# A change to a kernel

A Trainium2 kernel in raw Bass. Each change is traced through the code before it is run; then its result is given, and at the end why.

## The inputs

From the reference program:

~~~python
D_MODEL = 1024
BATCH = 1
SEQ = 1024
DEPTH = 2
GRID_W = 64
CTX_LEN = 256
CHUNK = 128
A_HEADS = 4
A_HEAD_DIM = 128
A_W = A_HEADS * A_HEAD_DIM
B_GROUPS = 4
B_GROUP_DIM = 128
B_W = B_GROUPS * B_GROUP_DIM
AB_IN = 3 * A_W + 2 * B_W
AB_OUT = A_W + B_W
C_HEADS = 16
C_KV_HEADS = 4
C_GROUP = C_HEADS // C_KV_HEADS
C_HEAD_DIM = 64
C_Q_W = C_HEADS * C_HEAD_DIM
C_KV_W = C_KV_HEADS * C_HEAD_DIM
C_IN = 2 * C_Q_W + 2 * C_KV_W
WINDOW = 128
Q_BLOCK = 128
ROPE_BASE = 10000.0
NORM_EPS = 1e-6
NEG_INF = -1e30
N_EVEN = (DEPTH + 1) // 2
N_ODD = DEPTH // 2
DEPTH_2 = 1
D_MIX = D_MODEL
ATTN_WIDTH = D_MIX // 2
HEAD_DIM = 64
N_HEADS = ATTN_WIDTH // HEAD_DIM
CONV_WIDTH = D_MIX - ATTN_WIDTH
CONV_GROUPS = CONV_WIDTH // HEAD_DIM
CONV_K = 31
D_IN = 3 * ATTN_WIDTH + N_HEADS + 2 * CONV_WIDTH
D_FF = int(math.ceil((8 * D_MODEL / 3) / 256) * 256)
N_MOD = 6
EPS = 1e-6
_drawn_inputs = setup_inputs
def setup_inputs(seed=0):
    out = dict(first_inputs(seed))
    for name, value in second_inputs(seed + 1).items():
        if name != "x":
            out[name + "_2"] = value
    return out
def setup_inputs(seed=0):
    import zlib
    import numpy as np
    out = dict(_drawn_inputs(seed))
    spreads = {}
    factors = {'ctx': 4.029,
     'norm_g': 7.674,
     'ada_b': 2.875,
     'v_norm_g': 8.0,
     'spatial_b': 8.0,
     'sink_logit': 8.0,
     'final_g': 2.745,
     'conv_b_2': 40.727,
     'conv_ln_g_2': 16.024,
     'conv_ln_b_2': 64.0,
     'mix_pre_g_2': 3.199,
     'mix_post_g_2': 10.475,
     'ffn_pre_g_2': 3.107,
     'ffn_post_g_2': 12.303,
     'ada_b_2': 3.614}
    for name, (base, spread) in spreads.items():
        noise = np.random.default_rng([zlib.crc32(name.encode()), seed]).standard_normal(out[name].shape)
        drawn = base * np.exp(spread * noise) if base else spread * noise
        out[name] = __import__('jax').numpy.asarray(drawn.astype(out[name].dtype))
    for name, factor in factors.items():
        out[name] = (out[name] * factor).astype(out[name].dtype)
    return out
~~~

## The kernel

This version passes the check below. Parts that the changes do not touch are left out, as marked.

~~~python
import math
from contextlib import ExitStack
import numpy as np
import concourse.bass as bass
from concourse import mybir
F32 = mybir.dt.float32
F32R = mybir.dt.float32r
ALU = mybir.AluOpType
ACT = mybir.ActivationFunctionType
AX = mybir.AxisListType
P = 128
D = 1024
KT = D // P
T = 1024
C = 256
HALF = 512
NB_T = T // P
EPS = 1e-6
NEG = -1e30
# ... lines 20 to 49 left out
def shape_tables():
# ... lines 51 to 55 left out
        both = np.concatenate([np.cos(ang) * s, -np.sin(ang) * s], axis=1)
# ... lines 57 to 60 left out
    both = np.concatenate([np.cos(ang) * s, -np.sin(ang) * s], axis=1)
# ... lines 62 to 71 left out
    left = np.where(m >= q, 0.0, -NEG)
# ... lines 73 to 81 left out
def plan():
# ... lines 83 to 87 left out
        tl.append(dict(kind=kind, name=name, layer=layer, group=group, part=part, ws=ws, kts=kts,
                       mid=mid, last=last, h=h, **kw))
# ... lines 90 to 92 left out
        tl.append(dict(kind=kind, name=name, **kw))
    def ada_beside(*vs):
        return [(v, k, x, slot("raw", ("ada", v, k, x), None)) for v in vs for k in range(KT) for x in range(2)]
    def adav(v, n, first=KT):
# ... lines 97 to 200 left out
    def ada_pool(v, half):
        tiles = [(v, k, x, slot("raw", ("ada", v, k, x), None)) for k in range(4 * half, 4 * half + 4) for x in range(2)]
# ... lines 203 to 319 left out
    def hidden(ch, p, w, last=True, **kw):
        lin(("fi", ch, p), "fi", ch, p, w, last=last, **kw)
    def hidden_out(ch, p, w, last=True, gs=(0, 1)):
# ... lines 323 to 340 left out
    def ada_half(half):
        tiles = [(11, k, x, slot("raw", ("ada", 11, k, x), None)) for k in range(4 * half, 4 * half + 4) for x in range(2)]
# ... lines 343 to 396 left out
def program(nc, a, marks, old):
    TL, SLOTS = plan()
    ctx = ExitStack()
    with ctx:
        slab = ctx.enter_context(nc.sbuf_tensor("slab", [P, 227328 // 4], F32))
        base = [None]
        def at(name, shape, dt, off):
            return nc.alloc_sbuf_tensor_at(name, [P] + shape, dt, offset=BASE + off)
        BASE = 1152
        HREG, WREG, XREG = 0, 81920, 122880
        MREG = 163840
        HXH, HXL = at("HXH", [KT, T], F32R, HREG), at("HXL", [KT, T], F32R, HREG + 32768)
        HCH, HCL = at("HCH", [KT, C], F32R, HREG + 65536), at("HCL", [KT, C], F32R, HREG + 73728)
# ... lines 410 to 435 left out
        IDF, IDR, ONF = small("IDF", [P]), small("IDR", [P], F32R), small("ONF", [P])
        MOD = small("MOD", [12, 2, KT])
        MX, SU, RC = ([small(f"{n}{b}", [4]) for b in range(2)] for n in ("MX", "SU", "RC"))
# ... lines 439 to 445 left out
        EX = o[0]
# ... lines 447 to 469 left out
        KS, VS = at("KS", [4, T + C], F32R, XREG), at("VS", [10, 4, P], F32R, XREG + 20480)
# ... lines 471 to 474 left out
        PB = [at(f"PB{b}", [4, 642], F32, HREG + 16384 + 10272 * b) for b in range(2)]
        PTH, PTL = at("PTH", [5, HALF], F32R, HREG + 36928), at("PTL", [5, HALF], F32R, HREG + 47168)
# ... lines 477 to 482 stand in the diff
        CSUM, CRST = at("CSUM", [T], F32, M), at("CRST", [T], F32, M + 4096)
        CSQ = [at(f"CSQ{b}", [T], F32, M + 8192 + 4096 * b) for b in range(2)]
# ... lines 485 to 510 left out
        PS = ctx.enter_context(nc.psum_tensor("PS", [P, 8, HALF], F32))
# ... lines 512 to 524 left out
        def did(semaphore, *names, by=1):
            counts[semaphore.name] = counts.get(semaphore.name, 0) + by
            for n in names:
                marks[n] = (semaphore, counts[semaphore.name])
        def so_far(semaphore):
            return counts[semaphore.name]
        def upto(*name):
            return of(*name)[1]
        def of(*name):
            name = name[0] if len(name) == 1 else name
            if not old:
                return products_done, 1
            s, v = old[name]
            return semaphores[s.name], v
# ... lines 539 to 542 left out
        products_done, scalar_done = sem("products_done"), sem("scalar_done")
        vector_done, gpsimd_done = sem("vector_done"), sem("gpsimd_done")
# ... lines 545 to 561 left out
        rq_loaded, g_loaded, ot_stored, nb_loaded = (
            [sem(f"{n}{b}") for b in range(2)]
            for n in ("rq_loaded", "g_loaded", "ot_stored", "nb_loaded"))
        HOME = {e["name"]: e["home"] for e in TL if e.get("home")}
# ... lines 566 to 625 left out
        PV_LAG, OTT_AT, OTA_AT = {"c": 3, "f": 2}, {"c": 11, "f": 13}, {"c": 13, "f": 14}
        PT_RING = {"c": 5, "f": 8}
        def spread(which):
            steps = 32 if which == "c" else 16
            tiles = {}
            for z in range(steps):
                n = tcount(z + 1, which) - tcount(z, which)
                for x, u in enumerate(AT[which][n]):
                    tiles.setdefault(4 * z + u, []).append((z, x))
# ... lines 635 to 640 stand in the diff
            return max(TB[which][z, x] for x in range(tile_count(z, which)))
        def weights_of(z, i4):
            return (PB2E, PB2O)[z % 2][z // 2 % 2][i4]
        def step_at(u, at, steps):
            z = (u - at) // 4
            return z if (u - at) % 4 == 0 and 0 <= z < steps else None
# ... lines 647 to 686 left out
        cur, only = 0, None
# ... lines 688 to 728 left out
        def bank(name, b, n=HALF, p0=0, p1=P):
# ... lines 730 to 754 left out
        def x_rows(part, tb, n=1):
# ... lines 756 to 773 left out
        CO_STARTS = (131, 132)
# ... lines 775 to 779 left out
        def store_out(queue, part, tb, x, g=slice(0, 2)):
# ... lines 781 to 786 left out
        def _(sp):
            with nc.allow_non_contiguous_dma(reason="small parameters"):
                sp.dma_start(IDF[:, :], a["t_ident"]).then_inc(rows_loaded, 16)
# ... lines 790 to 824 left out
            def load_q(b):
                kv, hf = b // 2, b % 2
                if b < 2:
                    for j in range(4):
                        sp.wait_ge(q_stored[j], upto("qst", ("q", 1, "h1"), j))
                if b == 1:
                    sp.wait_ge(products_done, upto("job", ("g", 1, "h1")))
                if b >= 2:
                    sp.wait_ge(products_done, upto("sc", "c", 16 * (b - 1) - 1))
                for x in range(2):
                    for half in range(2):
                        src = QXD[x][64 * half:64 * half + 64, 2 * kv:2 * kv + 2, hf * HALF:(hf + 1) * HALF]
                        for o_ in (slice(0, 64), slice(64, P)):
                            sp.dma_start(QS[b % 2][x][o_, half:4:2, :].bitcast(F32), src).then_inc(rq_loaded[b % 2], 16)
                            did(rq_loaded[b % 2], ("rql", b), by=16)
# ... lines 840 to 846 stand in the diff
                    sp.wait_ge(vector_done, upto("XW", 1))
                    sp.wait_ge(products_done, upto("job", ("g", 1, "h1")))
                sp.dma_start(GT[b % 2][:, :, :],
                             GD[:, 2 * kv:2 * kv + 2, hf * HALF:(hf + 1) * HALF]).then_inc(g_loaded[b % 2], 16)
                did(g_loaded[b % 2], ("gl", b), by=16)
            def load_qk(hd):
# ... lines 853 to 861 left out
                for dst, src in ((QH2, QHD), (QL2, QLD), (KS2, None)):
                    for o_, kd in ((slice(0, 64), KHD), (slice(64, P), KLD)):
                        sp.dma_start(dst[b][o_, :].bitcast(F32), (kd if src is None else src)[own_, p_, :]).then_inc(qk_loaded[b], 16)
                        did(qk_loaded[b], ("qkl", hd), by=16)
            def load_nb(hd):
                if hd >= 2:
                    sp.wait_ge(vector_done, upto("mx", "f", 4 * (2 * (hd - 2) + 1) + 3))
# ... lines 869 to 898 left out
            def load_rows(n):
                if n == 1:
                    sp.wait_ge(products_done, upto("sc", "c", 111))
                else:
                    sp.wait_ge(vector_done, upto("mx", "f", 55))
                for pair in range(4 if n == 1 else 2):
                    if n == 1:
                        sp.wait_ge(ot_stored[0], upto("ost", "c", 2 * pair))
                    elif pair == 0:
                        sp.wait_ge(ot_stored[0], upto("ost", "f", 0))
                        sp.wait_ge(ot_stored[1], upto("ost", "f", 1))
                    else:
                        sp.wait_ge(ot_stored[0], upto("ost", "f", 2))
                        sp.wait_ge(ot_stored[1], upto("ost", "f", 3, 0))
# ... lines 913 to 934 stand in the diff
                if f == 8:
                    store_v()
# ... lines 937 to 944 left out
                    load_rows(2)
# ... lines 946 to 1010 left out
        def _(pool):
            g = nc.gpsimd
            def split(n):
                r, m = RPOS[n], HALF
                pool.wait_ge(raw_loaded[r], upto("raw", n))
                if SLOTS[n][1][:2] == ("b2", "f"):
# ... lines 1017 to 1019 left out
                    g.tensor_tensor(WFL[:, :], RAW[:, r, 0:8 * KT], WFH[:, :].bitcast(F32), ALU.subtract).then_inc(gpsimd_done, 1)
# ... lines 1021 to 1042 left out
                g.tensor_tensor(WL[:, sw, 0:m], raw_of(n)[:, 0:m], WH[:, sw, 0:m].bitcast(F32), ALU.subtract).then_inc(gpsimd_done, 1)
# ... lines 1044 to 1060 left out
            def ada_tile(v, k, x, n):
                acc, cond = ada_acc(v, None, x)[:, :], CS[:, k, 2:3] if v >= 6 else CS[:, k, 0:1]
                pool.wait_ge(raw_loaded[RPOS[n]], upto("raw", n))
                if k == 0:
                    g.tensor_scalar(acc, raw_of(n), cond, 0.0, ALU.mult, ALU.add).then_inc(gpsimd_done, 1)
                else:
                    pool.wait_ge(gpsimd_done, so_far(gpsimd_done))
                    tmp = ATMP[1 if v < 8 else 0 if v < 11 else 2][:, :]
                    g.tensor_scalar(tmp, raw_of(n), cond, 0.0, ALU.mult, ALU.add).then_inc(gpsimd_done, 1)
                    did(gpsimd_done, ("ada_product", v, k, x))
                    pool.wait_ge(gpsimd_done, upto("ada_product", v, k, x))
                    g.tensor_tensor(acc, tmp, acc, ALU.add).then_inc(gpsimd_done, 1)
                did(gpsimd_done, ("ada_acc", v, None, k, x), ("rawfree", n))
            def page_weights(e):
# ... lines 1075 to 1083 left out
                def low(pg, i):
# ... lines 1085 to 1088 left out
                    g.tensor_tensor(WL[:, unit_slot(u), :], src, WH[:, unit_slot(u), :].bitcast(F32), ALU.subtract).then_inc(gpsimd_done, 1)
# ... lines 1090 to 1115 left out
            for e in TL:
# ... lines 1117 to 1146 left out
                ahead = [x["ws"][-1] for x in TL[:TL.index(e)] if x.get("ws")]
# ... lines 1148 to 1153 left out
                left = list(e["ada"])
                if left:
                    done[0] = left[-1][-1] + 1
                if e["kind"] == "attc":
                    pool.wait_ge(products_done, upto("job", ("adac", 5, 1)))
                    pool.wait_ge(vector_done, upto("kr", ("q", 1, "h1"), 3))
                    pool.wait_ge(products_done, upto("job", ("g", 1, "h1")))
# ... lines 1161 to 1176 stand in the diff
                            n = (4 * (s % 2) + i4 + 1) * P
                            pool.wait_ge(vector_done, upto("rc", "f", 4 * s + i4))
                            x = weights_of(s, i4)[:, :]
                            g.tensor_scalar(x, x, RC[s % 2][:, i4:i4 + 1], 1.0, ALU.mult, ALU.mult).then_inc(gpsimd_done, 1)
                            did(gpsimd_done, ("P", "f", s, i4))
                            if left and i4 in (0, 3):
                                ada_tile(*left.pop(0))
            split_until(len(SLOTS))
        @block.tensor
        def _(pe):
            mm = nc.tensor.matmul
            def three(out, wh, wl, xh, xl, first, last, group=True):
                kw = {} if group else {"skip_group_check": True}
                mm(out, wh, xh, start=first, stop=False, **kw)
                mm(out, wh, xl, start=False, stop=False, **kw)
                return mm(out, wl, xh, start=False, stop=last, **kw)
            def stat(name, n, part):
# ... lines 1194 to 1198 left out
                mm(bank(name, 0, w), ONF[:, :], sum_of(n, part)[:, 0:w], start=True, stop=True).then_inc(products_done, 1)
                did(products_done, ("job", name))
                if n == 2:
# ... lines 1202 to 1204 left out
                    mm(bank(name, 1, w), EPSM[:, :], SUM2[part][:, 0:w], start=False, stop=True).then_inc(products_done, 1)
# ... lines 1206 to 1315 left out
            for e in TL:
# ... lines 1317 to 1477 left out
                elif kind == "dft":
                    for x, r in enumerate((e["odd"], e["odd"] + 2)):
                        for q in range(2):
                            for i in range(2):
# ... lines 1482 to 1485 left out
                                for cs in range(2):
                                    w_ = slice(cs * 256, cs * 256 + 256)
# ... lines 1488 to 1495 left out
                elif kind == "dftc":
                    pe.wait_ge(vector_done, upto("AB", 9))
                    hc = [x[:, :, :].rearrange("p k c -> p (k c)") for x in (HCH, HCL)]
                    for kt in range(2):
                        n = e["ws"][kt]
                        pe.wait_ge(gpsimd_done, upto("w", n))
                        for cs in range(2):
                            w_ = slice(cs * 256, cs * 256 + 256)
# ... lines 1504 to 1518 left out
                elif kind == "yrows":
                    ch, half = e["ch"], e["half"]
                    off = PARTS[part][0] + half * 256
                    for k in range(KT):
                        pe.wait_ge(vector_done, upto("yadd", ch - 1, k // 4, part))
                        for t2 in range(2):
                            mm(bank(name, 2 * t2 + k // 4)[:, (k % 4) * P:(k % 4 + 1) * P],
                               Y[:, k, off + t2 * P:off + (t2 + 1) * P], IDF[:, :], is_transpose=True, start=k % 4 == 0, stop=False, skip_group_check=True)
                    for t2 in range(2):
# ... lines 1528 to 1536 left out
                        did(products_done, ("rows", part, 2 * half + t2), ("job", name),
                            *[("used", n) for w_ in e["wout"] for n in w_ if half + t2 == 2])
                elif kind == "attc":
# ... lines 1540 to 1545 stand in the diff
                            pe.wait_ge(*of("free", prev[name][1]))
                        if s < 32:
                            kv, i = s // 8, s % 8
# ... lines 1549 to 1554 stand in the diff
                            p0 = 1 if i in (0, 7) else 0
                            b0 = i - 1 if i > 0 else 0
                            nblk = 3 - p0
                            A_ = PS[:, sb, (1 + p0) * P:HALF]
                            kx = KS[:, kv, b0 * P:(b0 + nblk) * P]
                            mm(A_, qh, kx, start=True, stop=False, skip_group_check=True)
                            mm(A_, ql, kx, start=False, stop=True, skip_group_check=True)
                            B_ = PS[:, sb + 1, 0:256]
                            mm(B_, qh, KS[:, kv, T:T + C], start=True, stop=False)
                            ins = mm(B_, ql, KS[:, kv, T:T + C], start=False, stop=True)
                            hd = kv * 4 + h
                            if i == 0 or (h < 2 and i in (1, 7)):
                                sink = (PS[:, sb, p0 * P + 127:p0 * P + 128] if h < 2 else PS[:, sb + 1, 256:257])
# ... lines 1568 to 1591 stand in the diff
                            did(products_done, ("tr", "c", tb))
# ... lines 1593 to 1600 stand in the diff
                    for u in range(max(tiles) + PV_LAG["f"] + 1):
                        s, i4 = u // 4, u % 4
                        if u == 6:
                            conv_sums(("cvar", "x"), 2)
                        if u == min(tiles) + PV_LAG["f"]:
                            pe.wait_ge(*of("free", prev[name][1]))
                        if s < 16:
# ... lines 1608 to 1613 left out
                            else:
                                pe.wait_ge(vector_done, upto("mx", "f", u - 2))
                            pe.wait_ge(qk_loaded[hd % 2], upto("qkl", hd))
                            q = slice(i * P, (i + 1) * P)
                            for b in range(G + 1):
                                w_ = min(n - b * HALF, HALF)
# ... lines 1620 to 1628 left out
                        for z, j in tiles.get(u - PV_LAG["f"], []):
                            tb, hd, G = TB["f"][z, j], z // 2, z % 2
                            c0 = max(0, j - 4 * G) * P
                            last = j == 4 * G + 3
# ... lines 1633 to 1636 left out
                            pe.wait_ge(vector_done, upto("ptl", "f", tb))
                            mm(PS[:, 6 + z % 2, c0:HALF], VS2[hd % 2][:, j, :], PT2H[:, tb % PT_RING["f"], c0:HALF],
                               start=j == 0, stop=False, skip_group_check=True)
                            mm(PS[:, 6 + z % 2, c0:HALF], VS2[hd % 2][:, j, :], PT2L[:, tb % PT_RING["f"], c0:HALF],
                               start=False, stop=last, skip_group_check=True).then_inc(products_done, 1)
                            did(products_done, ("pvt", "f", tb), *([("pv", "f", z)] if last else []))
                        for z, j in tiles.get(u, []):
                            tb = TB["f"][z, j]
                            if tb >= 2:
                                pe.wait_ge(vector_done, upto("ptl", "f", tb - 2))
# ... lines 1647 to 1652 left out
                        if u in WO_STARTS:
                            if u == 71:
                                pe.wait_ge(vector_done, upto("mx", "f", 63))
                            lin_step(next(x for x in TL if x["name"] == ("wo", 0, "h0")), *WO_STARTS[u])
        @block.scalar
        def _(act):
            A = nc.scalar.activation
            stg, outn = [0], []
            def high_q(name, j):
                act.wait_ge(vector_done, upto("kr", name, j))
                at_ = QLINS.index(name)
# ... lines 1664 to 1672 left out
                act.dma_start(QXD[x][:, group * 4 + j, off:off + w], SQ[x][j][:, :].bitcast(F32)).then_inc(q_stored[j], 16)
                did(q_stored[j], ("qst", name, j), by=16)
# ... lines 1675 to 1680 stand in the diff
                did(scalar_done, ("pth", "c", tb))
            def weights_high2(z, j):
                tb, c0 = TB["f"][z, j], max(0, j - 4 * (z % 2)) * P
                act.wait_ge(products_done, upto("tr", "f", tb))
                if tb >= PT_RING["f"]:
                    act.wait_ge(products_done, upto("pvt", "f", tb - PT_RING["f"]))
                A(PT2H[:, tb % PT_RING["f"], c0:HALF], PS[:, 4 + tb % 2, c0:HALF], ACT.Copy).then_inc(scalar_done, 1)
                did(scalar_done, ("pth", "f", tb))
            def pv_act(z):
                act.wait_ge(products_done, upto("pv", "c", z))
                if z:
                    act.wait_ge(vector_done, upto("ota", z - 1))
# ... lines 1693 to 1712 left out
            def conv_square(j):
                act.wait_ge(vector_done, upto("cc", j))
                if j >= 2:
                    act.wait_ge(vector_done, upto("csqr", 1))
# ... lines 1717 to 1723 stand in the diff
                did(ot_stored[b % 2], ("ost", "c", b), by=16)
            def store_low(name):
# ... lines 1726 to 1732 left out
            def split_home(group, off, j, lo):
                if group == "v2":
                    return VSD[off + j * P:off + (j + 1) * P, :, lo, :]
                return {"q2": (QHD, QLD), "k2": (KHD, KLD)}[group][lo][:, j, off:off + HALF]
# ... lines 1737 to 1749 left out
            for e in TL:
# ... lines 1751 to 1754 left out
                if kind == "params":
# ... lines 1756 to 1773 left out
                    A(IDR[:, :], IDF[:, :], ACT.Copy).then_inc(scalar_done, 1)
# ... lines 1775 to 1798 left out
                elif kind == "sum":
                    n = e["n"]
                    w = PARTS[part][1]
                    for i, k in enumerate(e.get("ks", range(KT))):
# ... lines 1803 to 1813 left out
                        first = name in HOME and k == 0
                        A(sum_of(n, part)[:, 0:w] if first else tm(name, i, w), src, ACT.Square).then_inc(scalar_done, 1)
# ... lines 1816 to 2146 left out
                elif kind in ("abfetch", "abload"):
# ... lines 2148 to 2165 left out
                    hh = HXH[:, n, :] if n < 8 else HCH[:, 4 * (n - 8):4 * (n - 7), :].rearrange("p k c -> p (k c)")
# ... lines 2167 to 2286 left out
                elif kind == "attc":
                    tiles = spread("c")
                    for u in range(4 * 31 + OTT_AT["c"] + 1):
# ... lines 2290 to 2297 left out
                        if s < 32:
                            i = s % 8
                            lo = (128 if i in (0, 7) else 0) + h // 2
                            x = PB[s % 2][:, h, lo:641 + h // 2]
                            act.wait_ge(vector_done, upto("mx", "c", u))
                            A(x, x, ACT.Exp, scale=-1.0, bias=MX[s % 2][:, h:h + 1],
                              accum_out=SU[s % 2][:, h:h + 1]).then_inc(scalar_done, 1)
# ... lines 2305 to 2310 left out
                elif kind == "attf":
                    tiles = spread("f")
                    for u in range(4 * 15 + OTT_AT["f"] + 1):
# ... lines 2314 to 2323 left out
                        if s < 16:
                            n = (4 * (s % 2) + i4 + 1) * P
                            x = weights_of(s, i4)[:, :]
                            act.wait_ge(vector_done, upto("mx", "f", u))
                            A(x, x, ACT.Exp, scale=-1.0, bias=MX[s % 2][:, i4:i4 + 1],
                              accum_out=SU[s % 2][:, i4:i4 + 1]).then_inc(scalar_done, 1)
# ... lines 2330 to 2355 left out
        def _(dve):
            v = nc.vector
            def rope(name, j, off, w, dst=None):
# ... lines 2359 to 2371 left out
                v.tensor_tensor(x if dst is None else dst, x, y, ALU.add).then_inc(vector_done, 1)
                did(vector_done, ("kr", name, j), ("tm", (name, 2 * j + 1)), *([("tm", (name, 2 * j))] if dst is not None else []))
            def low_q(name, j):
                dve.wait_ge(scalar_done, upto("sq", name, j, 0))
                v.tensor_tensor(SQ[1][j][:, :], RX[j][:, :], SQ[0][j][:, :].bitcast(F32), ALU.subtract).then_inc(vector_done, 1)
                did(vector_done, ("sq", name, j, 1))
            def pv_dve(z):
# ... lines 2379 to 2383 left out
                o_ = OT[b % 2][:, :, i * P:(i + 1) * P]
                v.tensor_tensor(o_[0:64], src[0:64, 0, :, :], OTT[0:64, :, :], ALU.add).then_inc(vector_done, 1)
# ... lines 2386 to 2393 stand in the diff
                    dve.wait_ge(g_loaded[b % 2], upto("gl", b))
                    v.tensor_tensor(OT[b % 2][:, :, :], OT[b % 2][:, :, :], GT[b % 2][:, :, :], ALU.mult).then_inc(vector_done, 1)
                    did(vector_done, ("og", b))
# ... lines 2397 to 2411 left out
            def low_rows(n, part, ks):
                b = 0 if part == "h0" else 1
                for k in ks:
                    if part == "h0" and n == 1:
                        dve.wait_ge(gpsimd_done, upto("ada_acc", 10, None, KT - 1, 1))
                        if k == 1:
                            dve.wait_ge(products_done, upto("pvt", "c", TB["c"][31, 1]))
                        if k > 1:
                            dve.wait_ge(products_done, upto("pv", "c", 31))
                    if part == "h0" and n == 2:
                        if k >= 4:
                            dve.wait_ge(products_done, upto("tr", "f", TB["f"][15, {7: 4, 6: 6, 5: 7, 4: 7}[k]]))
# ... lines 2424 to 2426 left out
                    v.tensor_tensor(hs(part, k, 1), rows_of(n, part, k), hs(part, k, 0).bitcast(F32), ALU.subtract).then_inc(vector_done, 1)
# ... lines 2428 to 2430 left out
            for e in TL:
# ... lines 2432 to 2450 left out
                elif kind == "small":
                    dve.wait_ge(scalar_done, upto("swh"))
                    dve.wait_ge(scalar_done, upto("smallh"))
                    v.tensor_tensor(SWL[:, :, :].rearrange("p h q -> p (h q)"), bank(name, 0),
                                        SWH[:, :, :].rearrange("p h q -> p (h q)").bitcast(F32), ALU.subtract).then_inc(vector_done, 1)
                    did(vector_done, ("free", name))
                    v.tensor_tensor(CHL[:, :], CHRAW[:, :], CHH[:, :].bitcast(F32), ALU.subtract).then_inc(vector_done, 1)
                    did(vector_done, "small_split")
                elif kind == "adav":
                    vv, n = e["v"], e["n"]
                    for k in e["ks"]:
                        for x in range(2):
                            w_ = e["ws"][k]
                            dve.wait_ge(raw_loaded[RPOS[w_]], upto("raw", w_))
# ... lines 2465 to 2533 left out
                elif kind in ("stat", "statpost"):
# ... lines 2535 to 2538 left out
                    v.reciprocal(rstd_of(n, part, w), r_[:, 0:w]).then_inc(vector_done, 1)
                    did(vector_done, ("rstd", n, part))
                    dve.wait_ge(vector_done, so_far(vector_done))
                elif kind == "apply":
# ... lines 2543 to 2552 left out
                    def lo(i):
                        k = ks[i]
                        dve.wait_ge(scalar_done, upto("hi", n, part, k))
                        v.scalar_tensor_tensor(hs(part, k, 1), tm(name, i, w), shift(n, part, k), hs(part, k, 0).bitcast(F32),
                                               ALU.add, ALU.subtract).then_inc(vector_done, 1)
# ... lines 2558 to 2568 left out
                elif kind == "xw":
                    dve.wait_ge(scalar_done, upto("sq1", 2, part))
                    v.reciprocal(R1[part][:, :], R1[part][:, :]).then_inc(vector_done, 1)
# ... lines 2572 to 2579 left out
                elif kind in ("lin", "tok", "kv"):
# ... lines 2581 to 2584 left out
                    elif layer == "ab" and group == "xb" and part == "h1":
# ... lines 2586 to 2591 left out
                        v.tensor_tensor(x0, x0, x1, ALU.subtract).then_inc(vector_done, 1)
# ... lines 2593 to 2761 left out
                elif kind == "abload":
                    n = e["a"]
                    hl = HXL[:, n, :] if n < 8 else HCL[:, 4 * (n - 8):4 * (n - 7), :].rearrange("p k c -> p (k c)")
                    hh = HXH[:, n, :] if n < 8 else HCH[:, 4 * (n - 8):4 * (n - 7), :].rearrange("p k c -> p (k c)")
# ... lines 2766 to 2833 left out
                elif kind == "pages":
# ... lines 2835 to 2845 left out
                    def hidden_low(pg, p):
# ... lines 2847 to 2850 left out
                        v.tensor_tensor(AHL[:, x, c0:c0 + HALF], tm(name, t), AHH[:, x, c0:c0 + HALF].bitcast(F32),
                                        ALU.subtract).then_inc(vector_done, 1)
# ... lines 2853 to 2900 left out
                elif kind == "yrows":
                    for t2 in range(2):
# ... lines 2903 to 2915 left out
                        v.reciprocal(r, r).then_inc(vector_done, 1)
# ... lines 2917 to 2986 left out
                elif kind == "flog":
                    FA, FB, FC = (x[0:8, :] for x in FL)
                    dve.wait_ge(scalar_done, upto("fln"))
                    v.tensor_tensor(FC, FC, FB, ALU.subtract).then_inc(vector_done, 1)
# ... lines 2991 to 2996 left out
                elif kind == "cmean":
                    dve.wait_ge(scalar_done, upto("cmu"))
                    for j in range(4):
                        v.tensor_tensor(CA[:, j, :], CA[:, j, :], CRST[:, :], ALU.subtract).then_inc(vector_done, 1)
# ... lines 3001 to 3012 left out
                elif kind == "attc":
                    dve.wait_ge(masks_loaded, upto("masksm"))
                    tiles = spread("c")
# ... lines 3016 to 3025 stand in the diff
                            low(z, ti)
                        z = step_at(u, OTA_AT["c"], 32)
                        if z is not None:
                            pv_dve(z)
                        if s < 32:
                            i = s % 8
                            lo, x = (128 if i in (0, 7) else 0), h // 2
                            mask = {0: MK0, 7: MK7}.get(i, MKM)
                            src = PS[:, 2 * (u % 2):2 * (u % 2) + 2, :].rearrange("p b n -> p (b n)")[:, 127 + lo + x:768 + x]
                            dve.wait_ge(products_done, upto("sc", "c", u))
                            if s >= 2:
                                dve.wait_ge(products_done, upto("tr", "c", last_tile(s - 2, "c")))
                            v.tensor_tensor_reduce(out=PB[s % 2][:, h, lo + x:641 + x], in0=src, in1=mask[:, x:641 - lo + x],
# ... lines 3039 to 3051 stand in the diff
                            low_rows(1, "h0", CO_LOW[u])
                elif kind == "attf":
                    tiles = spread("f")
                    def low2(z, j):
                        tb, c0 = TB["f"][z, j], max(0, j - 4 * (z % 2)) * P
                        w_ = tb % PT_RING["f"]
# ... lines 3058 to 3061 left out
                        dve.wait_ge(scalar_done, upto("pth", "f", tb))
                        v.tensor_tensor(PT2L[:, w_, c0:HALF], PS[:, 4 + tb % 2, c0:HALF],
                                        PT2H[:, w_, c0:HALF].bitcast(F32), ALU.subtract).then_inc(vector_done, 1)
                        did(vector_done, ("ptl", "f", tb))
                    for u in range(4 * 15 + OTA_AT["f"] + 1):
# ... lines 3067 to 3081 left out
                        if 1 <= u <= 64:
                            y, b, hh = u - 1, (u - 1) // 4 % 2, (u - 1) % 4
                            dve.wait_ge(scalar_done, upto("exp", "f", y))
                            if y >= 8:
                                dve.wait_ge(gpsimd_done, upto("P", "f", y // 4 - 2, hh))
                            v.reciprocal(RC[b][:, hh:hh + 1], SU[b][:, hh:hh + 1]).then_inc(vector_done, 1)
# ... lines 3088 to 3097 left out
                        if u in CONV_TAIL[0:4]:
                            x = CRST[:, CONV_TAIL.index(u) * 256:(CONV_TAIL.index(u) + 1) * 256]
                            v.reciprocal(x, x).then_inc(vector_done, 1)
# ... lines 3101 to 3128 left out
~~~

## The check

Each version is built for the chip and then run in the instruction-level simulator with its race detector on. The run must end, and the outputs must be finite and agree with the reference within bounds. A version can fail by a data race, a semaphore race, a deadlock, NaN or inf, wrong values, a read of memory that it has not written, or a refusal by the build. The simulator fills memory that was never written with NaN and refuses most reads of bytes that still belong to an earlier tile.

## Change 1, to the kernel above

~~~diff
--- before.py
+++ after.py
@@ -477,6 +477,8 @@
         OT = [at(f"OT{b}", [2, HALF], F32, M + 8192 + 4096 * b) for b in range(2)]
         GT = [at(f"GT{b}", [2, HALF], F32, M + 16384 + 4096 * b) for b in range(2)]
         OTT = at("OTT", [2, P], F32, M + 24576)
+        PTF = [at(f"PTF{b}", [HALF], F32, EX + 4096 + 2048 * b) for b in range(4)]
+        RCB = [at(f"RCB{b}", [4, 64], F32, EX + 12288 + 1024 * b) for b in range(2)]
         MKM, MK0, MK7 = at("MKM", [642], F32, M + 25600), at("MK0", [514], F32, M + 28192), at("MK7", [514], F32, M + 30272)
         SINK = at("SINK", [16], F32, M + 32352)
         U = at("U", [4, T + TAPS - 1], F32, M)
@@ -635,6 +637,23 @@
             return tiles
         TILES = {w: [x for u, xs in sorted(spread(w).items()) for x in xs] for w in "cf"}
         TB = {w: {x: n for n, x in enumerate(TILES[w])} for w in "cf"}
+        POOL_C = (0,)
+        C_LAG = {x: 4 if x[1] in POOL_C else PV_LAG["c"] for x in TILES["c"]}
+        SPREAD_C, PRODUCTS_C = spread("c"), {}
+        for u0, xs_ in sorted(SPREAD_C.items()):
+            for x in xs_:
+                PRODUCTS_C.setdefault(u0 + C_LAG[x], []).append(x)
+        FIRST_C, LAST_C = {}, {}
+        for u0 in sorted(PRODUCTS_C):
+            for x in PRODUCTS_C[u0]:
+                FIRST_C.setdefault(x[0], x)
+                LAST_C[x[0]] = x
+        ADA_AT = [u0 for u0 in range(4, 124) if u0 % 4 == 0 or (u0 % 4 == 3 and u0 // 4 % 5 < 3)][:48]
+        GATE_AT = 15
+        SCALES = {}
+        for z in range(32):
+            for r in range(2):
+                SCALES[{30: 128, 31: 130}.get(z, 4 * z + 10) + r] = (z, r)
         def tile_count(z, which):
             return tcount(z + 1, which) - tcount(z, which)
         def last_tile(z, which):
@@ -840,7 +859,7 @@
             def load_g(b):
                 kv, hf = b // 2, b % 2
                 if b >= 2:
-                    sp.wait_ge(vector_done, upto("og", b - 2))
+                    sp.wait_ge(*of("og", b - 2))
                 else:
                     for j in range(3):
                         sp.wait_ge(*of("tm", (("g", 1, "h1"), 1 + j)))
@@ -913,22 +932,27 @@
                     sp.dma_start(LR[0][:, 2 * pair:2 * pair + 2, :],
                                  OD[:, 2 * pair:2 * pair + 2, 0:HALF]).then_inc(rows_back[pair], 16)
                     did(rows_back[pair], ("lr", n, "h0", pair), by=16)
+            ATT_LOADS = {}
+            for b in range(2, 8):
+                c = next((x for x in range(4, 48) if ADA_AT[x - 4] >= 16 * b - 14), 48)
+                ATT_LOADS.setdefault(c, []).append(b)
             def beside(n):
                 c, f = n - first_ada(8), n - first_wo
                 if n == RSLOTS:
                     load_small()
                 if c == -8:
                     load_q(0)
-                if 0 <= c <= 48 and c % 8 == 0:
-                    if c // 8 < 6:
-                        load_g(c // 8)
-                    else:
-                        load_q(7)
-                        load_g(6)
-                        load_g(7)
-                        load_rows(1)
-                if 0 <= c < 48 and c % 8 == 4:
-                    load_q(c // 8 + 1)
+                if c == 0:
+                    load_g(0)
+                    load_g(1)
+                if c == 4:
+                    load_q(1)
+                for b in range(2, 8):
+                    if c in ATT_LOADS and b in ATT_LOADS[c]:
+                        load_g(b)
+                        load_q(b)
+                if c == 48:
+                    load_rows(1)
                 if f == 0:
                     load_qk(0)
                     load_nb(0)
@@ -1161,16 +1185,42 @@
                 else:
                     pool.wait_ge(cum_stored, upto("cumst"))
                 if e["kind"] == "attc":
-                    for s in range(32):
-                        i = s % 8
-                        lo = 129 if i in (0, 7) else 1
-                        for h in range(4):
-                            pool.wait_ge(vector_done, upto("rc", "c", 4 * s + h))
-                            x = PB[s % 2][:, h, lo:641]
-                            g.tensor_scalar(x, x, RC[s % 2][:, h:h + 1], 1.0, ALU.mult, ALU.mult).then_inc(gpsimd_done, 1)
-                            did(gpsimd_done, ("P", "c", s, h))
-                            if left and s + h and h in (3, 0):
-                                ada_tile(*left.pop(0))
+                    def split_tile(z, ti):
+                        tb = TB["c"][z, ti]
+                        w_ = tb % PT_RING["c"]
+                        pool.wait_ge(scalar_done, upto("ptf", z, ti))
+                        if tb >= PT_RING["c"]:
+                            pool.wait_ge(products_done, upto("pvt", "c", tb - PT_RING["c"]))
+                        g.tensor_scalar(PTH[:, w_, :], PTF[z % 4][:, :], 1.0, 0.0, ALU.mult, ALU.add).then_inc(gpsimd_done, 1)
+                        did(gpsimd_done, ("pth", "c", tb))
+                        pool.wait_ge(gpsimd_done, upto("pth", "c", tb))
+                        g.tensor_tensor(PTL[:, w_, :], PTF[z % 4][:, :], PTH[:, w_, :].bitcast(F32), ALU.subtract).then_inc(gpsimd_done, 1)
+                        did(gpsimd_done, ("ptl", "c", tb), ("ptf_free", z))
+                    def spread_reciprocals(z):
+                        pool.wait_ge(vector_done, upto("rc", "c", z))
+                        if z >= 2:
+                            pool.wait_ge(products_done, upto("rb", z - 2, 1))
+                        g.tensor_scalar(RCB[z % 2][:, :, :], RC[z % 2][:, :].unsqueeze(2).broadcast_to([P, 4, 64]), 1.0, 1.0,
+                                        ALU.mult, ALU.mult).then_inc(gpsimd_done, 1)
+                        did(gpsimd_done, ("rcb", z))
+                    for u in range(4 * 31 + 9):
+                        z = step_at(u, 5, 32)
+                        if z is not None:
+                            spread_reciprocals(z)
+                        for z, ti in SPREAD_C.get(u - 1, []):
+                            if ti in POOL_C:
+                                split_tile(z, ti)
+                        z = step_at(u, GATE_AT, 32)
+                        if z is not None and z % 4 == 3:
+                            b = z // 4
+                            pool.wait_ge(vector_done, upto("ota", z))
+                            pool.wait_ge(vector_done, upto("gr", z, 1))
+                            g.tensor_tensor(OT[b % 2][:, :, :], OT[b % 2][:, :, :], GT[b % 2][:, :, :], ALU.mult).then_inc(gpsimd_done, 1)
+                            did(gpsimd_done, ("og", b))
+                        if u in ADA_AT:
+                            if u >= 8:
+                                pool.wait_ge(vector_done, upto("mx", "c", u - 4))
+                            ada_tile(*left[ADA_AT.index(u)])
                 else:
                     for s in range(16):
                         for i4 in range(4):
@@ -1540,6 +1590,14 @@
                     pe.wait_ge(*of("free", prev[name][0]))
                     pe.wait_ge(vector_done, upto("nsk"))
                     tiles = spread("c")
+                    def turn_reciprocals(z, r):
+                        if z >= 30:
+                            pe.wait_ge(vector_done, upto("gr", z - 1, r))
+                        pe.wait_ge(gpsimd_done, upto("rcb", z))
+                        nc.tensor.transpose(PS[:, 2 * r + 1, 384:HALF],
+                                            RCB[z % 2][:, 2 * r:2 * r + 2, :].rearrange("p h d -> p (h d)"),
+                                            IDF[:, :]).then_inc(products_done, 1)
+                        did(products_done, ("rb", z, r))
                     for u in range(max(tiles) + PV_LAG["c"] + 1):
                         s, h = u // 4, u % 4
                         if u == min(tiles):
@@ -1549,6 +1607,10 @@
                             sb = 2 * (u % 2)
                             if u >= 2:
                                 pe.wait_ge(vector_done, upto("mx", "c", u - 2))
+                            if u in SCALES:
+                                turn_reciprocals(*SCALES[u])
+                            if u - 2 in SCALES:
+                                pe.wait_ge(vector_done, upto("gr", *SCALES[u - 2]))
                             pe.wait_ge(rq_loaded[(s // 4) % 2], upto("rql", s // 4))
                             q = slice((i % 4) * P, (i % 4 + 1) * P)
                             qh, ql = (QS[(s // 4) % 2][x][:, h, q] for x in range(2))
@@ -1568,24 +1630,27 @@
                                 ins = mm(sink, ONF[0:1, :], NSK[0:1, hd:hd + 1], start=True, stop=True)
                             ins.then_inc(products_done, 1)
                             did(products_done, ("sc", "c", u))
-                        for z, ti in tiles.get(u - PV_LAG["c"], []):
+                        if 128 <= u < 132:
+                            pe.wait_ge(vector_done, upto("mx", "c", 126 + u % 2))
+                            turn_reciprocals(*SCALES[u])
+                        for z, ti in PRODUCTS_C.get(u, []):
                             tb, p_ = TB["c"][z, ti], key_blocks(z)[ti]
                             kv, i = z // 8, z % 8
                             blk = 8 + p_ - 3 if p_ >= 3 else (p_ - 1 if i == 0 else 5 + p_ if i == 7 else i - 1 + p_)
-                            last = ti == tile_count(z, "c") - 1
-                            if ti == 0 and z >= 2:
+                            first, last = FIRST_C[z] == (z, ti), LAST_C[z] == (z, ti)
+                            if first and z >= 2:
                                 pe.wait_ge(vector_done, upto("pvfree", "c", z - 2))
-                            pe.wait_ge(vector_done, upto("ptl", "c", tb))
-                            mm(PS[:, 6 + z % 2, :], VS[:, blk, kv, :], PTH[:, tb % PT_RING["c"], :], start=ti == 0, stop=False)
+                            pe.wait_ge(*of("ptl", "c", tb))
+                            mm(PS[:, 6 + z % 2, :], VS[:, blk, kv, :], PTH[:, tb % PT_RING["c"], :], start=first, stop=False)
                             mm(PS[:, 6 + z % 2, :], VS[:, blk, kv, :], PTL[:, tb % PT_RING["c"], :], start=False,
                                stop=last).then_inc(products_done, 1)
                             did(products_done, ("pvt", "c", tb), *([("pv", "c", z)] if last else []))
                         for z, ti in tiles.get(u, []):
                             tb, p_ = TB["c"][z, ti], key_blocks(z)[ti]
                             if tb >= 2:
-                                pe.wait_ge(vector_done, upto("ptl", "c", tb - 2))
+                                pe.wait_ge(*of("turned", "c", tb - 2))
                             for hh in range(4):
-                                pe.wait_ge(gpsimd_done, upto("P", "c", z, hh))
+                                pe.wait_ge(scalar_done, upto("exp", "c", 4 * z + hh))
                                 ins = nc.tensor.transpose(PS[:, 4 + tb % 2, hh * P:(hh + 1) * P],
                                                           PB[z % 2][:, hh, 1 + p_ * P:1 + (p_ + 1) * P], IDF[:, :])
                             ins.then_inc(products_done, 1)
@@ -1593,8 +1658,10 @@
                         if u in CO_STARTS:
                             if u == CO_STARTS[0]:
                                 pe.wait_ge(vector_done, upto("mx", "c", 127))
+                            else:
+                                pe.wait_ge(vector_done, upto("gr", 31, 1))
                             lin_step(next(x for x in TL if x["name"] == ("co", 0, "h0")), 0,
-                                     (0, 1) if u == CO_STARTS[0] else (2, 3))
+                                     (0, 2) if u == CO_STARTS[0] else (1, 3))
                 elif kind == "attf":
                     pe.wait_ge(scalar_done, upto("masks2"))
                     tiles = spread("f")
@@ -1675,6 +1742,12 @@
             def weights_high(z, ti):
                 tb = TB["c"][z, ti]
                 act.wait_ge(products_done, upto("tr", "c", tb))
+                if ti in POOL_C:
+                    if z >= 4:
+                        act.wait_ge(gpsimd_done, upto("ptf_free", z - 4))
+                    A(PTF[z % 4][:, :], PS[:, 4 + tb % 2, :], ACT.Copy).then_inc(scalar_done, 1)
+                    did(scalar_done, ("ptf", z, ti), ("turned", "c", tb))
+                    return
                 if tb >= PT_RING["c"]:
                     act.wait_ge(products_done, upto("pvt", "c", tb - PT_RING["c"]))
                 A(PTH[:, tb % PT_RING["c"], :], PS[:, 4 + tb % 2, :], ACT.Copy).then_inc(scalar_done, 1)
@@ -1717,7 +1790,7 @@
                 A(CSQ[j % 2][:, :], CA[:, j, :], ACT.Square).then_inc(scalar_done, 1)
                 did(scalar_done, ("csq", j))
             def store_o(act, b):
-                act.wait_ge(vector_done, upto("og", b))
+                act.wait_ge(*of("og", b))
                 kv, hf = b // 2, b % 2
                 act.dma_start(OD[:, 2 * kv:2 * kv + 2, hf * HALF:(hf + 1) * HALF],
                               OT[b % 2][:, :, :]).then_inc(ot_stored[b % 2], 16)
@@ -2386,8 +2459,6 @@
                 did(vector_done, ("ota", z))
                 v.tensor_tensor(o_[64:P], src[64:P, 1, :, :], OTT[64:P, :, :], ALU.add).then_inc(vector_done, 1)
                 did(vector_done, ("ota", z), ("pvfree", "c", z), ("free", "attc"))
-                if i == 3 and b < 7:
-                    gated(b)
             def gated(b):
                 if True:
                     dve.wait_ge(vector_done, so_far(vector_done))
@@ -3016,10 +3087,12 @@
                     def low(z, ti):
                         tb = TB["c"][z, ti]
                         w_ = tb % PT_RING["c"]
+                        if ti in POOL_C:
+                            return
                         dve.wait_ge(scalar_done, upto("pth", "c", tb))
                         v.tensor_tensor(PTL[:, w_, :], PS[:, 4 + tb % 2, :], PTH[:, w_, :].bitcast(F32),
                                         ALU.subtract).then_inc(vector_done, 1)
-                        did(vector_done, ("ptl", "c", tb))
+                        did(vector_done, ("ptl", "c", tb), ("turned", "c", tb))
                     for u in range(4 * 31 + OTA_AT["c"] + 1):
                         s, h = u // 4, u % 4
                         for z, ti in tiles.get(u - 1, [])[:1]:
@@ -3039,13 +3112,21 @@
                                                    scale=1.0, scalar=3e38, op0=ALU.add, op1=ALU.min,
                                                    accum_out=MX[s % 2][:, h:h + 1]).then_inc(vector_done, 1)
                             did(vector_done, ("mx", "c", u))
-                        if 1 <= u <= 128:
-                            y, b, hh = u - 1, (u - 1) // 4 % 2, (u - 1) % 4
-                            dve.wait_ge(scalar_done, upto("exp", "c", y))
-                            if y >= 8:
-                                dve.wait_ge(gpsimd_done, upto("P", "c", y // 4 - 2, hh))
-                            v.reciprocal(RC[b][:, hh:hh + 1], SU[b][:, hh:hh + 1]).then_inc(vector_done, 1)
-                            did(vector_done, ("rc", "c", y))
+                        z = step_at(u, 5, 32)
+                        if z is not None:
+                            dve.wait_ge(scalar_done, upto("exp", "c", 4 * z + 3))
+                            if z >= 2:
+                                dve.wait_ge(gpsimd_done, upto("rcb", z - 2))
+                            v.reciprocal(RC[z % 2][:, :], SU[z % 2][:, :]).then_inc(vector_done, 1)
+                            did(vector_done, ("rc", "c", z))
+                        if u in SCALES:
+                            z, r = SCALES[u]
+                            b = z // 4
+                            dve.wait_ge(products_done, upto("rb", z, r))
+                            dve.wait_ge(g_loaded[b % 2], upto("gl", b))
+                            x = GT[b % 2][:, r, z % 4 * P:(z % 4 + 1) * P]
+                            v.tensor_tensor(x, PS[:, 2 * r + 1, 384:HALF], x, ALU.mult).then_inc(vector_done, 1)
+                            did(vector_done, ("gr", z, r))
                         for z, ti in tiles.get(u - 1, [])[1:]:
                             low(z, ti)
                         if u in CO_LOW:
~~~

### Trace

1. Hunks in order.
 - 477: new PTF0-3 (2048 bytes each, EX+4096 to EX+12288) and RCB0-1 (1024 each, to EX+14336).
 - 635: tables C_LAG, PRODUCTS_C, FIRST_C, LAST_C, ADA_AT, SCALES.
 - 840, 913: load_g waits through `of`; the SP schedule changes.
 - 1161: Pool loses the scaling of PB; it gains tile splits, RCB, the gate product and ada at fixed u.
 - 1540 to 1593: PE transposes RCB into columns 384:512 of banks 1 and 3, orders products by PRODUCTS_C, waits on "turned", and changes the co banks.
 - 1675, 1717: ACT copies ti 0 to PTF; store_o waits through `of`.
 - 2386, 3016, 3039: DVE drops the gate for b<7, skips ti 0, takes one reciprocal per z, and scales GT ("gr").

2. Is the algebra kept? Weights stay unnormalised, so each output needs 1/SU of its query and head. RCB holds RC[:,h] over 64 columns. The transpose of `RCB[..., 2r:2r+2]` puts head 2r on partitions 0-63 and head 2r+1 on 64-127, queries along the free axis. The load of QS with `half:4:2` says head h is pair h//2, half h%2, which matches `GT[b%2][:, r, z%4*P...]` with b=z//4. The row maximum is the exp bias, so weights do not overflow. The algebra agrees.

3. SU, RC, MX. DVE at u=4z+5 waits exp 4z+3 and reads SU. The exp of z+2 waits mx 4z+8, a later DVE instruction. RC z waits rcb z-2. MX s+2 is written after `tr` of the last tile of s, and each transpose waited all four exps of s. All three are ordered, including the removed per-head P wait. The first attf write of RC follows gr(31), which needed rb(31) and hence rcb 31.

4. PSUM banks 1 and 3. SCALES: z=0 gives 10, 11; z=15 gives 70, 71; z=29 gives 126, 127; z=30 gives 128, 129; z=31 gives 130, 131. So u%2=r and bank 2r+1 is sb+1. Before the transpose PE waits mx u-2. Scores fill only 0:256 plus sink column 256. Does the transpose's start destroy the persistent sink? The Trainium skill's PSUM page says first_mm clears bits, not data, so the sink is safe, and B_ starts its own group afterwards. DVE reads gr(u) after mx u, so after sc u. PE's next write of that bank is u+2, closed by `pe.wait_ge(vector_done, upto("gr", *SCALES[u - 2]))`.

5. The tail. u=128 waits gr(29,0) and mx 126; 129 waits gr(29,1) and mx 127; 130 and 131 wait gr(30,r). co at 131 takes banks 0 and 2 after mx 127, while DVE may read 3. At 132 it waits gr(31,1), then takes 1 and 3. No shared bank is open.

6. RCB[z%2] is rewritten only after rb(z-2,1): Pool u=4z+5 needs PE u=4z+3. PE at 4z+10 needs Pool's 4z+5. No cycle, also at z=31 (Pool 129, PE 130).

7. Tiles. Each z has 5 tiles, or 4 at i=0 and 7. Bank 4+tb%2: tr tb waits "turned" tb-2, which is ACT's copy for ti 0 or DVE's subtract otherwise, the last reader each time. PTF[z%4] waits ptf_free z-4. PTH and PTL slot tb%5: Pool or ACT waits pvt tb-5, and DVE follows ACT's pth. PE waits Pool's or DVE's ptl through `of`, and Pool's ptl follows its pth. Does reordering break accumulation? FIRST_C and LAST_C are built in issue order, and z and z+1 use banks 6 and 7. Tile tb-5 lies at least four u back, so its product is issued by u0, before tr tb+2. No stall.

8. Is the lag-4 product inside the PE loop? The loop ends at max(tiles)+3; ti 0 is not in the last u if AT is ascending. AT is left out. Pool runs u to 132 and takes splits at u-1, up to 131. Tile 0 of z=31 comes after exp 127 and first of four, near 129.

9. Gates. z=3 at 27, z=7 at 43, z=19 at 91, z=27 at 123. z=31 would be 139, outside the Pool loop. The removed line was `if i == 3 and b < 7`, so b=7 was already gated elsewhere and `gated` stays; its caller is left out. Its GT is scaled by gr 28-31 at DVE u up to 131, before ota 31 at 137. For b<7 Pool waits ota z and gr (z,1).

10. Can SP block Pool? ADA_AT begins 4, 7, 8, 11, 12, 16, 20, 23, 24, 27, 28 and ends 120, 123: thirty multiples of 4 plus eighteen, which is 48 tiles. ATT_LOADS: b=2 at c=10 (ADA_AT[10]=28, gate 27); b=3 at 17 (47, gate 43); b=4 at 23 (63, gate 59); b=5 at 29 (76, gate 75); b=6 at 35 (91, gate 91, and the gate precedes ada in one u); b=7 at 42 (108, gate 107). No unloaded tile is needed before the gate that SP awaits. Q for b is needed at 16b, and tile c-1 is used at 27, 44, 60, 72, 88, 107, all below 16b. c=48 waits for the stores up to b=6, gate 123, with tile 47 loaded.

11. GT reload waits og b-2, which follows every gr of b-2. load_g(1) at c=0 uses the same else branch as load_g(0). No overwrite.

12. ACT's store_o. It now waits on Pool at 4z+15, which first splits the tile of about 4z+13. If ACT called store_o before copying that tile, a cycle would form. The call site is left out. The printed lines show no cycle.

13. Operands. Pool touches only SBUF; PTF is copied out of PSUM by ACT. gr has one PSUM input and an SBUF output. The fp32 transpose goes to PSUM. The broadcast steps zero in a free dimension. All legal.

14. low_rows k=1 waits pvt (31,1). If ti 0 is at u0+4 and ti 1 at u0+1+3, both fall in one u, and PRODUCTS_C appends ti 0 first, so that wait would still cover tile 0; AT is left out. The buffers it overwrites are not printed. What else lies at EX+4096 to EX+14336 is also left out.

15. Weighing. No printed line fails. Remaining exposure is the EX overlap, the store position on ACT and AT. The riskiest new access is the transpose into banks 1 and 3 beside the scores, closed by the gr wait two steps later. The forecast is a pass.

Verdict before the run: it passes the check (chance of passing: 75 in 100).

### Result

The version passed the check. It also gave the right result on a Trainium2 chip.

## Why change 1 passed

A near version failed with a data race:

~~~text
PsumBankConflict: PSUM bank conflict (core 0): PE WRITE(PS) and the earlier DVE READ(PS) both use PSUM bank 3, partitions 0-31, and nothing orders them: the earlier instruction is DVE instruction #1108 and engine PE is only synchronized with DVE instructions through #1107.
Prior Instruction I-26566 : DVE TensorTensor wait:S[g_loaded1]>=64 out=[dt.float32@GT1_179_set+640:[[1024, 128], [1, 128]]] in=[dt.float32@PS_set+1920:[[4096, 128], [1, 128]], dt.float32@GT1_179_set+640:[[1024, 128], [1, 128]]] op=AluOpType.mult  update:S[vector_done]++1
[cut]
~~~

From that version to this one:

~~~diff
--- before.py
+++ after.py
@@ -1592,8 +1592,6 @@
                     tiles = spread("c")
                     def turn_reciprocals(z, r):
-                        if (z, r) == (31, 0):
-                            pe.wait_ge(vector_done, upto("gr", 30, 0))
-                        if (z, r) == (31, 1):
-                            pe.wait_ge(vector_done, upto("gr", 30, 1))
+                        if z >= 30:
+                            pe.wait_ge(vector_done, upto("gr", z - 1, r))
                         pe.wait_ge(gpsimd_done, upto("rcb", z))
                         nc.tensor.transpose(PS[:, 2 * r + 1, 384:HALF],
~~~

PE issues the last four transposes of `RCB`, for z=30 and z=31, at u=128 to 131. The guard `if u - 2 in SCALES` stands under `if s < 32`, so it ends at u=127 and leaves the DVE reads made at u=126 and 127. At u=129 the mx wait reaches mx 127. DVE issues gr(29,1) after mx 127 in the same u, and that product reads bank 3.

The line that holds is `if z >= 30: pe.wait_ge(vector_done, upto("gr", z - 1, r))`. At u=129 it waits for gr(29,1).

The near version waited only for z=31. Its message names a DVE read at `PS_set+1920`, which is 3·512+384, so bank 3. `GT1_179_set+640` is 512+128, so r=1 and z%4=1. `g_loaded1` at 64 is the fourth load, b=7. That is gr(29,1). The PE write is likely the (30,1) transpose; #1107 is likely mx 127 and #1108 gr(29,1). The rule comes from the message, and the Trainium skill's PSUM page agrees: two engines need an order per bank and quadrant, whatever the columns.

The trace in hindsight. The forecast was right. Step 5 decided it: "129 waits gr(29,1) and mx 127" is the order the near version lacked. Step 4 is false in one claim: "PE's next write of that bank is u+2, closed by" the `SCALES[u - 2]` wait. The distance of two is right up to the read at u=130, but that wait does not cover reads from u=126 on. For reads at u=126 to 129 the next writes come at 128 to 131, outside `if s < 32`; the wait in `turn_reciprocals` closes them. Step 15's "closed by the gr wait two steps later" names no line; it holds for the transposes through the wait in `turn_reciprocals` as well, and not through the `SCALES[u - 2]` line alone. Step 7's four-u distance and "No stall", step 8's "near 129" and step 14's "ti 1 at u0+1+3" rested on AT, which is left out. Step 12 rested on the unprinted store site. The passing run settles the EX overlap, store-order and AT doubts for this version.

To carry over. When a PE write into a shared PSUM bank continues past the main loop's guard, check at each trip of the tail that a wait covers the last reader of that bank, and does not stop at an earlier instruction of the same DVE step.
